# A change to a kernel

A Trainium2 kernel in raw Bass. Each change is traced through the code before it is run; then its result is given, and at the end why.

## The inputs

From the reference program:

~~~python
D_MODEL = 1024
BATCH = 1
SEQ = 256
DEPTH = 2
N_EVEN = (DEPTH + 1) // 2
N_ODD = DEPTH // 2
GLA_HEADS = 4
GLA_DK = 64
GLA_DV = 128
GLA_GATE_RANK = 16
GLA_GATE_TAU = 16.0
GLA_CHUNK = 64
DSA_HEADS = 4
DSA_HEAD_DIM = 128
IDX_HEADS = 8
IDX_DIM = 64
DSA_TOPK = 256
POOL_WINDOWS = (2, 4, 8, 16)
POOL_GROUPS = 4
POOL_CH = 128
SB_HEADS = 4
SB_HEAD_DIM = 128
BLOCK_Q = 128
ROPE_THETA = 10000.0
NORM_EPS = 1e-6
D_FF = ((8 * D_MODEL + 3 * 256 - 1) // (3 * 256)) * 256
AB_SPLITS = (GLA_HEADS * GLA_DK, GLA_HEADS * GLA_DK, GLA_HEADS * GLA_DV, GLA_GATE_RANK,
             GLA_HEADS * GLA_DV,
             DSA_HEADS * DSA_HEAD_DIM, DSA_HEADS * DSA_HEAD_DIM, DSA_HEADS * DSA_HEAD_DIM,
             IDX_HEADS * IDX_DIM, IDX_DIM, IDX_HEADS)
AB_IN = sum(AB_SPLITS)
D_MIX_AB = GLA_HEADS * GLA_DV + DSA_HEADS * DSA_HEAD_DIM
CD_SPLITS = (POOL_GROUPS * POOL_CH, SB_HEADS * SB_HEAD_DIM, SB_HEADS * SB_HEAD_DIM,
             SB_HEADS * SB_HEAD_DIM)
def setup_inputs(seed=0):
    out = dict(first_inputs(seed))
    for name, value in second_inputs(seed + 1).items():
        if name != "x":
            out[name + "_2"] = value
    return out
def setup_inputs(seed=0):
    import zlib
    import numpy as np
    out = dict(_drawn_inputs(seed))
    spreads = {}
    factors = {'gla_gate_b': 8.0,
     'dsa_q_norm': 5.413,
     'dsa_k_norm': 6.76,
     'sb_q_norm': 5.036,
     'sb_k_norm': 4.875,
     'lambda_q1_2': 6.035,
     'lambda_k1_2': 5.227,
     'lambda_q2_2': 2.91,
     'attn_subln_g_2': 4.968,
     'ffn_norm_g_2': 4.506,
     'final_norm_g_2': 2.716}
    for name, (base, spread) in spreads.items():
        noise = np.random.default_rng([zlib.crc32(name.encode()), seed]).standard_normal(out[name].shape)
        drawn = base * np.exp(spread * noise) if base else spread * noise
        out[name] = __import__('jax').numpy.asarray(drawn.astype(out[name].dtype))
    for name, factor in factors.items():
        out[name] = (out[name] * factor).astype(out[name].dtype)
    return out
~~~

## The kernel

This version passes the check below. Parts that the changes do not touch are left out, as marked.

~~~python
import math
import concourse.bass as bass
from concourse import mybir
from concourse.alu_op_type import AluOpType as ALU
F32 = mybir.dt.float32
F32R = mybir.dt.float32r
I32 = mybir.dt.int32
ACT = mybir.ActivationFunctionType
AX = mybir.AxisListType.X
T = 256
M = 16
L = T + M
# ... lines 13 to 21 left out
E_N = 16
CAP = 2 * L // E_N
# ... lines 24 to 27 left out
NP = 64 + CAP
# ... lines 29 to 32 left out
CONSTS = [
    ("ones", 128), ("eps", 1), ("one", 1), ("inv", 2), ("ident", 128), ("before", 128), ("iota", CAP),
# ... lines 35 to 43 left out
    at, out = 0, {}
# ... lines 45 to 51 left out
CFIRST = COFF["ident"][0]
# ... lines 53 to 84 left out
for _e in range(1, E_N):
# ... lines 86 to 128 left out
        self.t, self.full, self.n, self.taken, self.before, self.done = t, full, n, taken, before, done
    def v(self, *shape):
        a = self.t[:, 0:math.prod(shape)]
        if len(shape) == 1:
            return a
        if len(shape) == 2:
            return a.rearrange("p (a b) -> p a b", b=shape[1])
        return a.rearrange("p (a b c) -> p a b c", b=shape[1], c=shape[2])
class Banks:
    def __init__(self, nc):
        self.t = [nc.alloc_psum_tensor(f"P{i}", [128, 512], F32) for i in range(NBANK)]
        self.full = [nc.alloc_semaphore(f"full{i}") for i in range(NBANK)]
        self.taken = [nc.alloc_semaphore(f"taken{i}") for i in range(NBANK)]
        self.n_full, self.n_taken = [0] * NBANK, [0] * NBANK
        self.turn, self.held, self.uses = 0, {}, {}
    def take(self, key, takers=1, hold=False):
# ... lines 145 to 148 left out
        before = self.n_taken[i]
        self.n_full[i] += 1
        self.n_taken[i] += takers
# ... lines 152 to 163 left out
    def v(self, a, b):
        return self.t[:, 0:a * b].rearrange("p (a b) -> p a b", b=b)
# ... lines 166 to 184 left out
        self.t, self.at = t, 0
# ... lines 186 to 210 left out
class Kit:
# ... lines 212 to 307 left out
    def tokens_of(self, e, c):
        return self.ex.XG[:, e % 2, c, :]
# ... lines 310 to 392 left out
class ExpertViews:
    def __init__(self, s):
# ... lines 395 to 399 left out
        self.OH = s.take(3, E_N * CAP)
# ... lines 401 to 403 left out
        s.at = 2432
        self.EX = [s.take(SLOT, at=s.at), s.take(SLOT, at=s.at + SLOT)]
        o = s.at + 2 * SLOT
        self.OG, self.OGT, self.Y = s.take(3, E_N * 64), s.take(8, L), s.take(2, D)
        assert s.at <= o, s.at
        s.at = o
        self.XF = s.take(2, D, at=s.at)
        self.FT = s.take(3, D)
        self.XG = s.take(2, KC, CAP)
        s.at = 14336
        self.EX.append(s.take(SLOT, at=s.at))
        s.at += SLOT
        odd = s.take(16, CAP)
        hidden = s.take(2, 512)
        self.HT, self.SG = hidden[0:CAP], hidden[64:64 + CAP]
        self.XT = s.take(512)
        self.HD = [s.take(16, CAP), odd]
        self.ss, self.fr = s.take(2, 2), s.take(2, 4)
        assert s.at <= 21440, s.at
def pe_bank(nc, k, key, takers=1, hold=False):
    u = k.banks.take(key, takers, hold)
    if u.before:
        nc.tensor.wait_ge(u.taken, u.before)
    return u
def pe_busy(nc, k, u, n, cols=256):
    for _ in range(n):
        nc.tensor.matmul(u.t[:, 0:cols], k.cc("ones"), k.C[:, 0:cols], start=True, stop=True)
def pe_chunk(nc, k, key, wap, j, h, n, hn=None, busy=0):
    u = pe_bank(nc, k, key)
    pe_busy(nc, k, u, busy)
# ... lines 434 to 436 left out
        ins = nc.tensor.matmul(u.t[:, 0:n], wap[:, c, j * 128:(j + 1) * 128], h[:, c, :], start=c == 0, stop=c == KC - 1)
# ... lines 438 to 442 left out
        ins = nc.tensor.matmul(u.t[0:m, :], h[:, c, r:r + m], wap[:, c, :], start=c == 0, stop=c == KC - 1)
# ... lines 444 to 481 left out
        ins = pe.matmul(u.t[:, 0:n], wl[:, m, :], mh[:, m, :], start=False, stop=m == KC - 1)
# ... lines 483 to 501 left out
def pe_ab(nc, k):
    pe, s, v, P, ring = nc.tensor, k.sem, k.ab, k.banks, k.ring
# ... lines 504 to 506 left out
    def ada(i, busy=4):
        w = ring["ada", 0, i]
        u = pe_bank(nc, k, ("ada", i))
        pe_busy(nc, k, u, busy, 128)
# ... lines 511 to 516 left out
    def ada_turned(n, i, busy=2):
        t = P["ada", i]
        u = pe_bank(nc, k, ("ada_t", i))
        pe_busy(nc, k, u, busy, 128)
# ... lines 521 to 542 left out
    un = pe_bank(nc, k, "narrow", takers=2, hold=True)
# ... lines 544 to 554 left out
    u = pe_bank(nc, k, "gate", takers=2)
# ... lines 556 to 558 left out
        ins = pe.matmul(u.t[:, 256 * i:256 * i + 256], v.G1[0:17, i * 128:(i + 1) * 128], k.GUP[0:17, :], start=True, stop=True)
# ... lines 560 to 571 left out
    for i in range(2):
        ins = pe.transpose(u.v(2, 8)[:, i, :], v.IWR[0:8, i * 128:(i + 1) * 128], k.cc("ident")[0:8, 0:8])
# ... lines 574 to 604 left out
    for i in range(2):
        for p in range(2):
            ins = pe.transpose(u.v(2, 2, 128)[:, i, p, :], KDf[:, p, i * 128:(i + 1) * 128], k.cc("ident"))
# ... lines 608 to 678 left out
        per = 512 // nk
# ... lines 680 to 688 left out
    def turned(i):
        LG = v.LG1 if i else v.LG0
        pe.wait_ge(s["softmax"], 4 if i else 8)
        for j in range(i + 1):
            u = pe_bank(nc, k, ("pt", i, j))
            for hd in range(4):
                ins = pe.transpose(u.v(4, 128)[:, hd, :], LG[:, hd, j * 128:(j + 1) * 128], k.cc("ident"))
# ... lines 696 to 715 left out
    turned(1)
    last_gate(0)
    turned(0)
# ... lines 719 to 742 left out
def pe_ffn(nc, k, layer):
    pe, s, v, P = nc.tensor, k.sem, k.ffn[layer], k.banks
# ... lines 745 to 758 left out
    def gate_up_first():
        uses = [pe_bank(nc, k, ("raw", layer, n), takers=2) for n in range(4)]
# ... lines 761 to 810 left out
    for i in range(1, 11):
        gate_up(i)
        if i == 1:
            bb += [pe_bank(nc, k, ("ffn", layer, j), takers=2, hold=True) for j in range(4)]
        down(i - 1)
    down(10)
def pe_cd(nc, k):
    pe, s, v, P, ring = nc.tensor, k.sem, k.cd, k.banks, k.ring
# ... lines 819 to 825 left out
    def first():
        uses = [pe_bank(nc, k, ("sq", j), takers=2) for j in range(4)]
        P.turn = P.held["ffn", 0, 0]
# ... lines 829 to 884 left out
    after = k.cc("after")
# ... lines 886 to 907 left out
def pe_diff(nc, k):
    pe, s, v, P, ring = nc.tensor, k.sem, k.diff, k.banks, k.ring
# ... lines 910 to 925 left out
        P.turn = P.held["ffn", 1, 0]
# ... lines 927 to 993 left out
    def turn_p(hd):
        P0 = v.PB[hd % 2][0]
        for j, (kr, km) in enumerate(TILES):
            u = pe_bank(nc, k, ("turn", hd, j))
            for i, (r, m) in enumerate(TILES):
                if j == 0:
                    pe.wait_ge(s["asoft"], 12 * hd + 4 * i + 4)
                ins = pe.transpose(u.t[0:km, r:r + m], P0[0:m, i, kr:kr + km], k.cc("ident")[0:m, 0:m])
# ... lines 1002 to 1032 left out
    chunk("cx", 3)
    pv(1)
    attend(3)
    chunk("cc", 0)
    turn_p(2)
    subln(1)
    chunk("cc", 1)
    pv(2)
    chunk("cc", 2)
    turn_p(3)
    subln(2)
    chunk("cc", 3)
    pv(3)
    chunk("cb", 0)
    subln(3)
    for j in range(1, 4):
        chunk("cb", j)
    pe.wait_ge(s["onorm"], 4)
    for j in range(4):
        t = P["cb", j]
        pe.wait_ge(t.taken, t.done)
    pe_out_proj(nc, k, "diff", v.MIX, L)
def pe_experts(nc, k):
    pe, s, v, P, ring = nc.tensor, k.sem, k.ex, k.banks, k.ring
    ident, ones = k.cc("ident"), k.cc("ones")
    u = pe_bank(nc, k, "router")
    pe.wait_ge(s["routed"], 1)
    for c in range(KC):
        t, o = P["diff", "out", c], 32 * (c % 4)
        pe.wait_ge(t.taken, t.done)
        a, n = KC * L + SMALL * c, 2 * SMALL if c < 4 else SMALL
        ins = pe.matmul(u.t[o:o + n, 0:L], k.HWC[:, a:a + n], k.X[:, c, :], start=c < 4, stop=c >= 4)
    ins.then_inc(u.full, 1)
    u = pe_bank(nc, k, ("rms", "ffn2"))
    pe.wait_ge(s["squares"], 6 * OUT_STATS.index("ffn2") + 6)
    for i, (r, m) in enumerate(TILES):
        pe.matmul(u.t[:, i:i + 1], k.HWC[:, r:r + 128], ones[:, 0:1], start=i == 0, stop=False, skip_group_check=True)
    pe.wait_ge(s["square"], SQ["ffn2"] + KC)
    for i, (r, m) in enumerate(TILES):
        ins = pe.matmul(u.t[0:m, i:i + 1], k.H[:, KC - 1, r:r + m], ones[:, 0:1], start=False, stop=True, skip_group_check=True)
    ins.then_inc(u.full, 1)
    u = pe_bank(nc, k, "route")
    t = P["router"]
    pe.wait_ge(t.taken, t.done)
    pe.wait_ge(s["sel"], 1)
    for i, (r, m) in enumerate(TILES):
        ins = pe.matmul(u.v(3, 16)[0:m, i, :], v.LG[:, r:r + m], v.SEL, start=True, stop=True)
    ins.then_inc(u.full, 1)
    def turn_tokens(i):
        r, m = TILES[i]
        for half in range(2):
            u = pe_bank(nc, k, ("tokens", i, half))
            for c in range(4):
                ins = pe.transpose(u.t[0:m, c * 128:(c + 1) * 128], k.X[:, half * 4 + c, r:r + m], ident)
            ins.then_inc(u.full, 1)
    turn_tokens(0)
    turn_tokens(1)
    u = pe_bank(nc, k, "affinity")
    for i, (r, m) in enumerate(TILES):
        pe.wait_ge(s["raff"], 2 * i + 2)
        ins = pe.transpose(u.t[0:16, r:r + m], v.AFF[0:m, i, :], ident[0:m, 0:m])
    ins.then_inc(u.full, 1)
    turn_tokens(2)
    u = pe_bank(nc, k, "picked")
    pe_busy(nc, k, u, 11)
    pe.wait_ge(s["rtop"], 10)
    for i, (r, m) in enumerate(TILES):
        ins = pe.transpose(u.v(3, 16)[0:m, i, :], v.WK[0:16, 6 + r:6 + r + m], ident[0:16, 0:16])
    ins.then_inc(u.full, 1)
    u = pe_bank(nc, k, "rank")
    pe_busy(nc, k, u, 1)
    t = P["picked"]
    pe.wait_ge(t.taken, t.done)
    for i, (r, m) in enumerate(TILES):
        for j in range(i + 1):
            km = TILES[j][1]
            lt = k.cc("before")[0:km, 0:m] if j == i else ones[0:km, 0:m]
            ins = pe.matmul(u.v(3, 16)[0:m, i, :], lt, v.MSK[0:km, j, :], start=j == 0, stop=j == i)
    ins.then_inc(u.full, 1)
    for i in range(3):
# ... lines 1113 to 1137 stand in the diff
        for i, (r, m) in enumerate(TILES):
            pe.wait_ge(s["og"], i + 1)
            ins = pe.transpose(u.t[0:NP, r:r + m], v.OG[0:m, i, g * 128:g * 128 + NP], ident[0:m, 0:m])
        ins.then_inc(u.full, 1)
    def gate_up(e, i):
        wg, wu = k.weight_at("g", e, i), k.weight_at("u", e, i)
        u = pe_bank(nc, k, ("egu", e, i))
        pe.wait_ge(wg.sem, wg.n)
        pieces = (e, i) == (E_N - 1, 3)
        if not pieces:
            pe.wait_ge(wu.sem, wu.n)
# ... lines 1149 to 1158 stand in the diff
            ins = pe.matmul(u.t[64:64 + CAP, :], xs, wu.v(KC, 512)[:, c, :], start=c == 0, stop=c == KC - 1)
            if c + 1 in PIECES.get(("g", e, i), ())[1:-1]:
                ins.then_inc(s["first_used"], 1)
        ins.then_inc(u.full, 1)
        wg.left = wu.left = (u.full, u.n)
    def turn_hidden(e, i):
        u = pe_bank(nc, k, ("eturn", e, i))
        t = P["egu", e, i]
        pe.wait_ge(t.taken, t.done)
        for j in range(4):
            ins = pe.transpose(u.t[:, j * CAP:(j + 1) * CAP], v.HT[:, i % 2, j * 128:(j + 1) * 128], ident[0:CAP, 0:CAP])
        ins.then_inc(u.full, 1)
    def down(e, i, u):
        w = k.weight_at("d", e, i)
        pieces = e == E_N - 1 and i >= 2
        if not pieces:
            pe.wait_ge(w.sem, w.n)
        t = P["eturn", e, i]
        pe.wait_ge(t.taken, t.done)
        for c in range(4):
            if pieces and (i == 3 or c % 2 == 0):
                pe.wait_ge(s[f"last{c // 2 if i == 2 else 2 + c}"], 16)
            hs = v.HD[e % 2][:, 4 * i + c, :]
            first, end = i == 0 and c == 0, i == 3 and c == 3
            pe.matmul(u.t[0:CAP, :], hs, w.v(4, 1024)[:, c, 0:512], start=first, stop=end)
            ins = pe.matmul(u.t[64:64 + CAP, :], hs, w.v(4, 1024)[:, c, 512:1024], start=first, stop=end)
            if e == 0 and c < 3:
                ins.then_inc(s["first_used"], 1)
        if i < 3:
            ins.then_inc(s["edown"], 1)
            w.left = (s["edown"], 3 * e + i + 1)
        else:
            ins.then_inc(u.full, 1)
            w.left = (u.full, u.n)
    def combine(g):
        pe.wait_ge(P["eo", 2 * g + 1].taken, P["eo", 2 * g + 1].done)
        pe.wait_ge(P["back", g].taken, P["back", g].done)
        for c in range(KC):
            u = pe_bank(nc, k, ("comb", g, c))
            pe.matmul(u.t[:, 0:L], v.Y[0:NP, g % 2, c * 128:(c + 1) * 128], v.OGT[0:NP, g, :], start=True, stop=True).then_inc(u.full, 1)
    def turn_residual(i):
        t = P["comb", 6, KC - 1]
        pe.wait_ge(t.taken, t.done)
        for half in range(2):
            u = pe_bank(nc, k, ("fin", i, half), hold=True)
            for c in range(4):
                pe.matmul(u.t[:, c * 128:(c + 1) * 128], k.X[:, 4 * half + c, M + 128 * i:M + 128 * i + 128], ident,
                          start=c == 0, stop=False, skip_group_check=True)
    def combine_last():
        t = P["eo", E_N - 1]
        pe.wait_ge(t.taken, t.done)
        pe.wait_ge(P["back", 7].taken, P["back", 7].done)
        for i in range(2):
            for half in range(2):
# ... lines 1213 to 1220 stand in the diff
            back_map(e - 1)
        if e in COMBINE_AT:
            combine(COMBINE_AT[e])
        for i in range(1, 4):
            if e == E_N - 1 and i < 3:
                turn_residual(i - 1)
            gate_up(e, i)
            turn_hidden(e, i - 1)
        u = pe_bank(nc, k, ("eo", e), takers=2, hold=True)
# ... lines 1230 to 1240 stand in the diff
    pe_ab(nc, k)
    pe_ffn(nc, k, 0)
    pe_cd(nc, k)
    pe_ffn(nc, k, 1)
    pe_diff(nc, k)
    pe_experts(nc, k)
def act_table(nc, n):
    nc.scalar.add_instruction(mybir.InstLoadActFuncSet(
        name=nc.get_next_instruction_name(), engine=mybir.EngineType.Activation, act_func_set_id=n, ins=[], outs=[]))
def act_out(nc, u, dst, src, f=ACT.Copy, **kw):
    nc.scalar.wait_ge(u.full, u.n)
    nc.scalar.activation(dst, src, f, **kw).then_inc(u.taken, 1)
def act_rms(nc, k, name, ps, n, a):
    i, s, u = RMS_AT[name], k.sem, k.banks["rms", name]
    nc.scalar.wait_ge(u.full, u.n)
    nc.scalar.activation(a, ps, ACT.Ln, bias=k.cc("eps"), scale=1.0 / n).then_inc(s["ln"], 1)
    nc.scalar.wait_ge(s["ln"], 2 * i + 1)
    nc.scalar.activation(a, a, ACT.Exp, scale=-0.5).then_inc(s["ln"], 1)
def act_stat(nc, k, name, c0):
    act_rms(nc, k, name, k.banks["rms", name].t[:, 0:L - c0], D, k.RS[:, 2, 0:L - c0])
def act_head_square(nc, k, name, m):
    i, h, s, u, a = RMS_AT[name], HEADS.index(name), k.sem, k.banks["rms", name], m[3]
    nc.scalar.wait_ge(u.full, u.n)
    nc.scalar.activation(a, u.t[:, :], ACT.Ln, bias=k.cc("eps"), scale=1.0 / 128).then_inc(s["ln"], 1)
    nc.scalar.activation(m[2], u.t[:, :], ACT.Identity, bias=k.cc("eps"), scale=1.0 / 128).then_inc(u.taken, 1)
    nc.scalar.wait_ge(s["ln"], 2 * i + 1)
    nc.scalar.activation(a, a, ACT.Exp, scale=-0.5).then_inc(s["ln"], 1)
    nc.scalar.wait_ge(s["ln"], 2 * i + 2)
    nc.scalar.activation(m[1], a, ACT.Square).then_inc(s["lnsq"], 1)
def act_head(nc, k, name, m):
    act_rms(nc, k, name, k.banks["rms", name].t[:, :], 128, m[3])
def act_square(nc, k, c0, c, u=None, n=None):
    if u is not None:
        nc.scalar.wait_ge(u.taken, u.done if n is None else n)
    nc.scalar.activation(k.H[:, c, c0:L], k.X[:, c, c0:L], ACT.Square).then_inc(k.sem["square"], 1)
def act_swap(nc, k, dst, src, rows):
    for z in range(0, 128, 2 * rows):
        nc.scalar.activation(dst[z:z + rows], src[z + rows:z + 2 * rows], ACT.Copy).then_inc(k.sem["swap"], 1)
        nc.scalar.activation(dst[z + rows:z + 2 * rows], src[z:z + rows], ACT.Copy).then_inc(k.sem["swap"], 1)
def act_shift(nc, k, name, layer):
    nc.scalar.wait_ge(k.sem["sa"], sa_done(layer, 0))
    for c in range(KC):
        nc.scalar.wait_ge(k.sem["hs"], HS[name] + c + 1)
        h = k.H[:, c, M:L]
        nc.scalar.activation(h, h, ACT.Identity, bias=k.shift(layer, 0)[:, c:c + 1]).then_inc(k.sem["hn"], 1)
def act_ab(nc, k, high):
    act, s, v, P = nc.scalar, k.sem, k.ab, k.banks
    act_table(nc, SET_SILU)
    act.wait_ge(s["cols_in"], 16)
    act.wait_ge(s["czeros"], 1)
    act.activation(k.C32[:, :, 0:1], k.C8.rearrange("p (a b) -> p a b", b=1), ACT.Silu).then_inc(s["cols"], 1)
    act_table(nc, SET_EXP)
    act.wait_ge(s["x"], 16)
    for c in range(KC):
        act_square(nc, k, M, c)
    act_stat(nc, k, "mix0", M)
    for c in range(KC):
        if c % 4 == 0:
            act.wait_ge(s["sa"], 1 + c // 4)
            u = P["ada_t", c // 4]
            act.wait_ge(u.taken, u.done)
        act.wait_ge(s["xr"], c + 1)
        h = k.H[:, c, M:L]
        act.activation(h, h, ACT.Identity, bias=k.shift(0, 0)[:, c:c + 1], scale=k.SA[:, 0, c:c + 1]).then_inc(s["hn"], 1)
    u = P["narrow"]
    act.wait_ge(s["g1one"], 1)
    act_out(nc, u, v.G1[0:16, :], u.t[0:16, 0:T])
    act_out(nc, u, v.IWR[0:8, :], u.t[32:40, 0:T], scale=(8.0 ** -0.5) * (64.0 ** -0.5))
    act_out(nc, P["ik"], v.IK[:, 0, :], P["ik"].t[:, 0:T])
    u = P["gate"]
    act_out(nc, u, v.GT, u.t[:, :], ACT.Abs)
    act.wait_ge(u.taken, u.done - 1)
    act.activation(v.GT, v.GT, ACT.Exp, scale=-1.0).then_inc(s["gate_a"], 1)
    act.wait_ge(s["gate_a"], 1)
    act.activation(v.GT, v.GT, ACT.Ln, bias=k.cc("one")).then_inc(s["gate_a"], 1)
    act_table(nc, SET_SIN)
    act.wait_ge(s["angle"], 10)
    act.activation(flat(v.SIN), v.AN, ACT.Sin).then_inc(s["trig"], 1)
    act.wait_ge(s["angle"], 12)
    act.activation(flat(v.COS), v.AK, ACT.Sin).then_inc(s["trig"], 1)
# ... lines 1321 to 1324 left out
    def chunk(name, j, dst, scale=1.0):
        act_out(nc, P[name, j], dst, P[name, j].t[:, 0:T], scale=scale)
    chunk("iq", 0, v.IQ[:, 0, :])
    act_out(nc, P["iw"], v.IW, P["iw"].v(2, 8))
# ... lines 1329 to 1335 left out
    act_out(nc, u, v.BT.rearrange("p a b -> p (a b)"), u.t[:, :])
# ... lines 1337 to 1351 left out
    for i in range(2):
        act_out(nc, P["gv", i], v.V[:, i, :], P["gv", i].t[:, :])
    act_out(nc, P["kdt"], v.TR[:, 1, :], P["kdt"].t[:, :])
    def relu(i, grp):
# ... lines 1356 to 1358 left out
        for par in range(2):
            u = P["score", i, grp, par]
            act_out(nc, u, v.RL[:, par * 2:par * 2 + 2, 0:nk], u.v(2, nk), ACT.Relu)
# ... lines 1362 to 1370 left out
    for par in range(2):
        act_out(nc, P["gla_o", par], OTv[:, :, par, :], P["gla_o", par].v(2, T))
# ... lines 1373 to 1393 left out
    act_out(nc, P["dv", 0], v.VA[:, 0, :], P["dv", 0].t[:, :])
    for z in range(2):
        act_head_square(nc, k, f"dk{z}", v.norms[z])
    act_out(nc, P["dv", 1], v.VA[:, 1, :], P["dv", 1].t[:, :])
# ... lines 1398 to 1413 left out
    def turned(i):
        for j in range(i + 1):
            o = 8 * (1 - i) + 4 * j
            act_out(nc, P["pt", i, j], v.PT[:, o:o + 4, :], P["pt", i, j].v(4, 128))
    act_head(nc, k, "go0", v.gated[0])
    turned(1)
    act_head(nc, k, "go1", v.gated[1])
    turned(0)
    chunk("gr", 2, v.RL[:, 2, :])
    for i in (1, 0):
        act_out(nc, P["av", i], v.MIX[:, 4:8, i * 128:(i + 1) * 128], P["av", i].v(4, 128))
# ... lines 1425 to 1501 left out
    act, s, v, P = nc.scalar, k.sem, k.ffn[layer], k.banks
# ... lines 1503 to 1548 left out
    act, s, v, P = nc.scalar, k.sem, k.cd, k.banks
# ... lines 1550 to 1557 left out
    act, s, v, P = nc.scalar, k.sem, k.diff, k.banks
# ... lines 1559 to 1567 left out
def act_cd(nc, k, high):
    act, s, v, P = nc.scalar, k.sem, k.cd, k.banks
    act_stat(nc, k, "mix1", M)
    act_shift(nc, k, "mix1", 1)
    def chunk(name, j, dst):
        act_out(nc, P[name, j], dst, P[name, j].t[:, 0:T])
# ... lines 1574 to 1634 left out
    act_out(nc, P["sv", 0], v.V[:, 0, :], P["sv", 0].t[:, :])
# ... lines 1636 to 1639 left out
    act_out(nc, P["sv", 1], v.V[:, 1, :], P["sv", 1].t[:, :])
    for g in range(4):
        act_out(nc, P["pooled", g], v.MIX[:, g, :], P["pooled", g].t[:, 0:T], scale=k.vv("pool_scale", g, g + 1))
    for hd in range(4):
        act_out(nc, P["values", hd], v.MIX[:, 4 + hd, :], P["values", hd].t[:, 0:T])
# ... lines 1645 to 1653 left out
def act_diff(nc, k, split):
    act, s, v, P = nc.scalar, k.sem, k.diff, k.banks
    act_stat(nc, k, "mix2", 0)
    act_out(nc, P["lam"], v.LM[:, 2:4], P["lam"].t[:, 0:2], ACT.Exp)
    def chunk(name, j, dst):
        act_out(nc, P[name, j], dst, P[name, j].t[:, 0:L])
    def rows(i):
        r, m = TILES[i]
        act_out(nc, P["v2", i], v.V[0:m, i, :], P["v2", i].t[0:m, :], scale=v.RT[0:m, i:i + 1])
# ... lines 1663 to 1672 left out
    def turn_p(hd):
# ... lines 1674 to 1676 left out
        for j, (kr, km) in enumerate(TILES):
            act_out(nc, P["turn", hd, j], v.AT[0:km, hd % 2, j, :], P["turn", hd, j].t[0:km, 0:L])
    def pv(hd):
        u = P["pv", hd]
        act_out(nc, u, v.OT[:, hd, :], u.t[:, 0:L])
# ... lines 1682 to 1686 left out
        act_rms(nc, k, f"sl{hd}", P["rms", f"sl{hd}"].t[:, 0:L], 128, v.bufs[hd % 2][:, 3, 0:L])
    for j in range(4):
        chunk("q2", j, v.Q[:, j, :])
        split.upto(NSPLIT + j + 1)
    for j in range(4):
        chunk("k2", j, v.K[:, j, :])
        split.upto(NSPLIT + j + 5)
    u = P["rt"]
    act.wait_ge(u.full, u.n)
    act.activation(v.RT[:, 0:2], u.t[:, 0:2], ACT.Copy).then_inc(s["rooted_t"], 1)
    act.activation(v.RT[0:16, 2:3], u.t[0:16, 2:3], ACT.Copy).then_inc(u.taken, 1)
    act.wait_ge(s["rooted_t"], 1)
    act.wait_ge(u.taken, u.done)
    rows(0)
    attend(0)
    rows(1)
    rows(2)
    split.upto(16)
    attend(1)
    split.upto(17)
    chunk("cx", 0, v.CX[:, 0, :])
    split.upto(18)
    turn_p(0)
    chunk("cx", 1, v.CX[:, 1, :])
    split.upto(19)
    act.wait_ge(s["drope"], 7)
    pv(0)
    split.upto(20)
    attend(2)
    chunk("cx", 2, v.CX[:, 2, :])
    split.upto(21)
    turn_p(1)
    subln(0)
    chunk("cx", 3, v.CX[:, 3, :])
    split.upto(22)
    act.wait_ge(s["drope"], 8)
    pv(1)
    attend(3)
    turn_p(2)
    split.upto(23)
    subln(1)
    pv(2)
    split.upto(24)
    turn_p(3)
    subln(2)
    pv(3)
    subln(3)
    act.wait_ge(*k.split_left[18])
    act_out_high(nc, k, "diff", 0)
    for c in range(3):
        act.wait_ge(s["onorm"], c + 1)
        act_mix_high(nc, k, "diff", v.MIX, c)
    act.wait_ge(*k.split_left[22])
    act_out_high(nc, k, "diff", 1)
    act.wait_ge(s["onorm"], 4)
    act_mix_high(nc, k, "diff", v.MIX, 3)
    for j in range(4):
        u = P["cb", j]
        act.wait_ge(u.taken, u.done)
        act_mix_high(nc, k, "diff", v.MIX, 4 + j)
    act.wait_ge(*k.split_left[23])
    act_out_high(nc, k, "diff", 2)
    for c in range(KC):
        act_out_next(nc, k, "diff", c)
        act_square(nc, k, 0, c, P["diff", "out", c])
def act_experts(nc, k):
    act, s, v, P = nc.scalar, k.sem, k.ex, k.banks
    act_out(nc, P["router"], v.LG, P["router"].t[:, 0:L])
    act_rms(nc, k, "ffn2", P["rms", "ffn2"].t[:, 0:3], D, v.RQ[:, 2, :])
    u, roots = P["route"], v.RQ[:, 0, :]
    act.wait_ge(u.full, u.n)
    act.wait_ge(s["rscaled"], 1)
    for i, (r, m) in enumerate(TILES):
        act.activation(v.AFF[0:m, i, :], u.v(3, 16)[0:m, i, :], ACT.Exp, bias=v.mx[0:m, i:i + 1], scale=roots[0:m, i:i + 1],
                       accum_out=v.sm[0:m, i:i + 1]).then_inc(s["rexp"] if i < 2 else u.taken, 1)
    def turn_tokens(i):
        m = TILES[i][1]
        for half in range(2):
            act_out(nc, P["tokens", i, half], v.FT[0:m, i, half * 512:half * 512 + 512], P["tokens", i, half].t[0:m, :],
                    scale=roots[0:m, i:i + 1])
# ... lines 1767 to 1774 stand in the diff
        if 4 * e + i >= 2:
            t = P["egu", e, i - 2] if i >= 2 else P["egu", e - 1, i + 2]
            act.wait_ge(t.taken, t.done)
        act.activation(v.SG[:, i % 2, :], u.t[0:CAP, :], ACT.Silu).then_inc(s["esilu"], 1)
    act_table(nc, SET_SILU)
    pick(0)
    for e in range(E_N):
        gate(e, 0)
        if 1 <= e <= 8:
            act_out(nc, P["back", e - 1], v.OGT[0:NP, e - 1, :], P["back", e - 1].t[0:NP, 0:L])
# ... lines 1785 to 1792 stand in the diff
        u, g, r = P["eo", e], e // 2, 64 * (e % 2)
        act.wait_ge(u.full, u.n)
        if e == 0:
            act.wait_ge(s["yzero"], 1)
        if g >= 2:
            t = P["comb", g - 2, KC - 1]
            act.wait_ge(t.full, t.n)
        act.activation(v.Y[r:r + CAP, g % 2, 0:512], u.t[0:CAP, :], ACT.Copy).then_inc(u.taken, 1)
    def squares(i, half):
        u, n = P["fin", i, half], 2 * i + half
        act.wait_ge(u.full, u.n)
        act.activation(k.HWC[:, 512 * n:512 * n + 512], u.t[:, :], ACT.Square, accum_out=v.ss[:, i, half:half + 1]).then_inc(u.taken, 1)
    def root(i):
        a = v.fr[:, i, 1:2]
        act.wait_ge(s["fin_rs"], 5 * i + 1)
        act.activation(a, v.fr[:, i, 0:1], ACT.Ln, bias=k.cc("eps"), scale=1.0 / D).then_inc(s["fin_root"], 1)
        act.wait_ge(s["fin_root"], 2 * i + 1)
        act.activation(a, a, ACT.Exp, scale=-0.5).then_inc(s["fin_root"], 1)
    def final(i):
        x = v.XF[:, i, 512:1024]
        act.wait_ge(s["weighed"], 2 * i + 2)
        act.wait_ge(s["fin_rs"], 5 * i + 5)
        act.activation(x, x, ACT.Identity, scale=v.fr[:, i, 3:4]).then_inc(s["final_a"], 1)
    squares(0, 0)
    squares(0, 1)
    squares(1, 0)
    root(0)
    squares(1, 1)
    root(1)
    final(0)
    final(1)
def scalar_program(nc, k):
    high, split = [ActHigh(nc, k, layer) for layer in range(2)], ActSplit(nc, k)
    act_ab(nc, k, high[0])
    act_ffn(nc, k, 0, high[0], split)
    act_cd(nc, k, high[1])
    act_ffn(nc, k, 1, high[1], split)
    act_diff(nc, k, split)
    act_experts(nc, k)
def dve_rms_begin(nc, k, name, ps, n, r, v, a):
    i, s, u = RMS_AT[name], k.sem, k.banks["rms", name]
    nc.vector.wait_ge(s["ln"], 2 * i + 1)
    nc.vector.tensor_scalar(v, ps, 1.0 / n, EPS, ALU.mult, ALU.add).then_inc(u.taken, 1)
    nc.vector.wait_ge(s["ln"], 2 * i + 2)
    nc.vector.tensor_tensor(r, a, a, ALU.mult).then_inc(s["rs"], 1)
def dve_rms_end(nc, k, name, r, v, a):
    i, s, u = RMS_AT[name], k.sem, k.banks["rms", name]
    nc.vector.wait_ge(u.taken, u.done)
    nc.vector.wait_ge(s["rs"], rms_done(name) - 2)
    nc.vector.scalar_tensor_tensor(out=v, in0=v, scalar=-0.5, in1=r, op0=ALU.mult, op1=ALU.mult).then_inc(s["rs"], 1)
    nc.vector.wait_ge(s["rs"], rms_done(name) - 1)
    nc.vector.scalar_tensor_tensor(out=r, in0=v, scalar=1.5, in1=a, op0=ALU.add, op1=ALU.mult).then_inc(s["rs"], 1)
def dve_rms(nc, k, name, ps, n, r, v, a):
    dve_rms_begin(nc, k, name, ps, n, r, v, a)
    dve_rms_end(nc, k, name, r, v, a)
def rms_done(name):
    n = RMS_AT[name] + 1
    return 3 * n - sum(x in HEADS for x in RMS[:n])
def dve_stat(nc, k, name, c0):
    n = L - c0
    dve_rms(nc, k, name, k.banks["rms", name].t[:, 0:n], D, k.RS[:, 0, 0:n], k.RS[:, 1, 0:n], k.RS[:, 2, 0:n])
def dve_heads(nc, k, name, bufs, src, weight):
    def begin(z):
        m, n = bufs[z], f"{name}{z}"
        dve_rms_begin(nc, k, n, k.banks["rms", n].t[:, :], 128, m[1], m[2], m[3])
    def end(z):
        m, n, x = bufs[z], f"{name}{z}", src[:, 512 * z:512 * z + 512]
        dve_rms_end(nc, k, n, m[1], m[2], m[3])
        nc.vector.wait_ge(k.sem["rs"], rms_done(n))
        nc.vector.scalar_tensor_tensor(out=x, in0=x, scalar=weight, in1=m[1], op0=ALU.mult, op1=ALU.mult).then_inc(k.sem["norm"], 1)
    begin(0)
    end(0)
    begin(1)
    end(1)
def dve_heads_refine(nc, k, name, bufs, src, weight, *half):
    s, dve = k.sem, nc.vector
    for z in half:
        n, x = f"{name}{z}", src[:, 512 * z:512 * z + 512]
        u, r, v, a = k.banks["rms", n], bufs[z][1], bufs[z][2], bufs[z][3]
        dve.wait_ge(u.taken, u.done)
# ... lines 1873 to 1929 left out
    s, done = k.sem, 6 * OUT_STATS.index(stat)
# ... lines 1931 to 1970 left out
    dve, s, v, P = nc.vector, k.sem, k.ab, k.banks
# ... lines 1972 to 2062 left out
    at = [0]
# ... lines 2064 to 2126 left out
        per = 512 // nk
# ... lines 2128 to 2184 left out
    dve, s, v, P = nc.vector, k.sem, k.ffn[layer], k.banks
# ... lines 2186 to 2250 left out
    dve, s, v, P = nc.vector, k.sem, k.cd, k.banks
# ... lines 2252 to 2327 left out
def dve_diff(nc, k, split):
    dve, s, v, P = nc.vector, k.sem, k.diff, k.banks
# ... lines 2330 to 2425 left out
    rope("q2", v.Q, 1, 2)
    split.upto(9)
    rope("q2", v.Q, 2, 3)
    rope("q2", v.Q, 3, 4)
    split.upto(11)
    rope("k2", v.K, 0, 5)
    split.upto(12)
    rope("k2", v.K, 1, 6)
    split.upto(13)
    rope("k2", v.K, 2, 7)
    rope("k2", v.K, 3, 8)
    split.upto(14)
    attend(0)
    attend(1)
    split.upto(16)
    attend(2)
    split.upto(18)
    subln(0)
    split.upto(19)
    attend(3)
    gated(0)
    split.upto(20)
    subln(1)
    gated(1)
    split.upto(22)
    convolve(0)
    gated(2)
    split.upto(23)
    convolve(1)
    subln(2)
    gated(3)
    split.upto(24)
    convolve(2)
    convolve(3)
    convolved(0)
    subln(3)
    for j in range(1, 4):
        convolved(j)
    groups = k.cc("ident").rearrange("p (g e) -> p e g", e=32)[:, 0:16, :]
    dve.tensor_reduce(k.ex.SEL, groups, AX, ALU.add).then_inc(s["sel"], 1)
    dve_mix_low(nc, k, "diff", v.MIX, *range(KC))
    dve_out_low(nc, k, "diff", 0)
    dve_out_proj(nc, k, "diff", L, 0, None, "ffn2")
def dve_experts(nc, k):
    dve, s, v, P = nc.vector, k.sem, k.ex, k.banks
    u, t, roots = P["route"], P["rms", "ffn2"], v.RQ[:, 0, :]
    dve_rms_begin(nc, k, "ffn2", t.t[:, 0:3], D, roots, v.RQ[:, 1, :], v.RQ[:, 2, :])
    dve.wait_ge(u.full, u.n)
    dve.wait_ge(s["wkzero"], 2)
    for a, b, m in ((0, 2, 128), (2, 3, TILES[2][1])):
        dve.tensor_reduce(v.mx[0:m, a:b], u.v(3, 16)[0:m, a:b, :], AX, ALU.max, negate=True).then_inc(s["rmax"], 1)
    dve_rms_end(nc, k, "ffn2", roots, v.RQ[:, 1, :], v.RQ[:, 2, :])
    dve.wait_ge(s["rs"], rms_done("ffn2"))
    dve.wait_ge(s["rmax"], 2)
    dve.tensor_tensor(v.mx, v.mx, roots, ALU.mult).then_inc(s["rscaled"], 1)
    for i, (r, m) in enumerate(TILES):
        if i < 2:
            dve.wait_ge(s["rexp"], i + 1)
        else:
            dve.wait_ge(u.taken, u.done)
        dve.reciprocal(v.sm[0:m, i:i + 1], v.sm[0:m, i:i + 1]).then_inc(s["raff"], 1)
        dve.wait_ge(s["raff"], 2 * i + 1)
        dve.tensor_scalar(v.AFF[0:m, i, :], v.AFF[0:m, i, :], v.sm[0:m, i:i + 1], None, ALU.mult).then_inc(s["raff"], 1)
    u = P["affinity"]
    dve.wait_ge(u.full, u.n)
    dve.tensor_copy(v.WK[0:16, 6:6 + L], u.t[0:16, 0:L]).then_inc(u.taken, 1)
    dve.wait_ge(u.taken, u.done)
    for n in range(5):
        if n:
            dve.wait_ge(s["rtop"], 2 * n)
        dve.max(v.m8[0:16, :], v.WK[0:16, :]).then_inc(s["rtop"], 1)
        dve.wait_ge(s["rtop"], 2 * n + 1)
        dve.match_replace(v.WK[0:16, :], v.m8[0:16, :], v.WK[0:16, :], -1.0).then_inc(s["rtop"], 1)
    u = P["picked"]
    dve.wait_ge(u.full, u.n)
    for i, (r, m) in enumerate(TILES):
        dve.tensor_scalar(v.MSK[0:m, i, :], u.v(3, 16)[0:m, i, :], 0.0, None, ALU.is_lt).then_inc(s["rmask"] if i < 2 else u.taken, 1)
    t, u = u, P["rank"]
    dve.wait_ge(u.full, u.n)
    dve.wait_ge(t.taken, t.done)
# ... lines 2506 to 2521 stand in the diff
                                         op0=ALU.add, op1=ALU.mult).then_inc(s["rank"] if i < 2 else u.taken, 1)
                if i < 2:
                    dve.wait_ge(s["rank"], i + 1)
                else:
                    dve.wait_ge(u.taken, u.done)
            o = v.OH[0:m, i, a * CAP:b * CAP].rearrange("p (e s) -> p e s", s=CAP)
# ... lines 2528 to 2536 stand in the diff
        if n >= 2:
            t = P["eturn", e, i - 2] if i >= 2 else P["eturn", e - 1, i + 2]
            dve.wait_ge(t.full, t.n)
        dve.tensor_tensor(v.HT[:, i % 2, :], u.t[64:64 + CAP, :], v.SG[:, i % 2, :], ALU.mult).then_inc(u.taken, 1)
    def turned(e, i):
        u = P["eturn", e, i]
        dve.wait_ge(u.full, u.n)
        if e >= 2 and i == 0:
            t = P["eo", e - 2]
            dve.wait_ge(t.full, t.n)
        dve.tensor_copy(v.HD[e % 2][:, 4 * i:4 * i + 4, :], u.v(4, CAP)).then_inc(u.taken, 1)
    def combine(g):
        for c in range(KC):
            u = P["comb", g, c]
            dve.wait_ge(u.full, u.n)
            if c == 0:
                t = P["diff", "out", KC - 1] if g == 0 else P["comb", g - 1, KC - 1]
                dve.wait_ge(t.taken, t.done)
            dve_residual(nc, k, u, u.t[:, 0:L], c, 0, None)
    for e in range(E_N):
        hidden(e, 0)
        if e in COMBINE_AT:
            combine(COMBINE_AT[e])
        for i in range(1, 4):
            hidden(e, i)
            turned(e, i - 1)
        turned(e, 3)
        if e < E_N - 1:
            pick(e + 1)
            gather_picks(e + 1)
        u, g, r = P["eo", e], e // 2, 64 * (e % 2)
        dve.wait_ge(u.full, u.n)
        if e == 0:
            dve.wait_ge(s["yzero"], 1)
        if g >= 2:
            t = P["comb", g - 2, KC - 1]
            dve.wait_ge(t.full, t.n)
        dve.tensor_copy(v.Y[r:r + CAP, g % 2, 512:1024], u.t[64:64 + CAP, :]).then_inc(u.taken, 1)
    def weighed(i, half):
        u = P["fin", i, half]
        dve.wait_ge(u.taken, u.done)
        dve.tensor_tensor(v.XF[:, i, half * 512:half * 512 + 512], u.t[:, :], k.CB[:, half * 512:half * 512 + 512], ALU.mult).then_inc(s["weighed"], 1)
    def sums(i):
        f, n = v.fr[:, i, :], 5 * i
        for half in range(2):
            u = P["fin", i, half]
            dve.wait_ge(u.taken, u.done)
        dve.tensor_tensor(f[:, 0:1], v.ss[:, i, 0:1], v.ss[:, i, 1:2], ALU.add).then_inc(s["fin_rs"], 1)
        dve.wait_ge(s["fin_rs"], n + 1)
        dve.tensor_scalar(f[:, 2:3], f[:, 0:1], 1.0 / D, EPS, ALU.mult, ALU.add).then_inc(s["fin_rs"], 1)
    def root(i):
        f, n = v.fr[:, i, :], 5 * i
        dve.wait_ge(s["fin_root"], 2 * i + 2)
        dve.tensor_tensor(f[:, 3:4], f[:, 1:2], f[:, 1:2], ALU.mult).then_inc(s["fin_rs"], 1)
        dve.wait_ge(s["fin_rs"], n + 3)
        dve.scalar_tensor_tensor(out=f[:, 2:3], in0=f[:, 2:3], scalar=-0.5, in1=f[:, 3:4], op0=ALU.mult, op1=ALU.mult).then_inc(s["fin_rs"], 1)
        dve.wait_ge(s["fin_rs"], n + 4)
        dve.scalar_tensor_tensor(out=f[:, 3:4], in0=f[:, 2:3], scalar=1.5, in1=f[:, 1:2], op0=ALU.add, op1=ALU.mult).then_inc(s["fin_rs"], 1)
    def final(i):
        x = v.XF[:, i, 0:512]
        dve.wait_ge(s["weighed"], 2 * i + 1)
        dve.wait_ge(s["fin_rs"], 5 * i + 5)
        dve.tensor_scalar(x, x, v.fr[:, i, 3:4], None, ALU.mult).then_inc(s["final_d"], 1)
    dve.wait_ge(s["fin_in"], 16)
    weighed(0, 0)
    sums(0)
    weighed(0, 1)
    weighed(1, 0)
    root(0)
    sums(1)
    final(0)
    weighed(1, 1)
    root(1)
    final(1)
def vector_program(nc, k):
    low, split = [DveLow(nc, k, layer) for layer in range(2)], DveSplit(nc, k)
    dve_ab(nc, k, low[0])
    dve_ffn(nc, k, 0, low[0], split)
    dve_cd(nc, k, low[1])
    dve_ffn(nc, k, 1, low[1], split)
# ... lines 2617 to 2621 left out
    pool, s, v, P = nc.gpsimd, k.sem, k.ab, k.banks
# ... lines 2623 to 2651 left out
    pool, s, v, P = nc.gpsimd, k.sem, k.cd, k.banks
# ... lines 2653 to 2657 left out
    pool, s, v, P = nc.gpsimd, k.sem, k.diff, k.banks
# ... lines 2659 to 2671 left out
def pool_experts(nc, k):
    pool, s, v, P = nc.gpsimd, k.sem, k.ex, k.banks
# ... lines 2674 to 2683 left out
    for i, (r, m) in enumerate(TILES):
        o = v.OH[0:m, i, :].rearrange("p (e s) -> p e s", s=CAP)
        af = v.AFF[0:m, i, :].rearrange("p (e a) -> p e a", a=1).to_broadcast([m, E_N, CAP])
        pool.tensor_tensor(v.OG[0:m, i, :].rearrange("p (e s) -> p e s", s=64)[:, :, 0:CAP], o, af, ALU.mult).then_inc(s["og"], 1)
# ... lines 2688 to 2697 left out
def sync_program(nc, k):
    sp, s, A, P = nc.sync, k.sem, k.A, k.banks
# ... lines 2700 to 2772 left out
    for tiles, left in REFILLS:
# ... lines 2774 to 2787 left out
    for e in range(E_N):
        if e:
            for i in range(4):
                for x in "gu":
                    if (x, e, i) not in PIECES_OF and (x, e, i) != ("u", E_N - 1, 3):
# ... lines 2793 to 2796 left out
        if e == E_N - 1:
# ... lines 2798 to 2802 left out
        for i in range(4):
            if e and (e < E_N - 1 or i < 2) and ("d", e, i) not in PIECES_OF:
                beside_ring("d", e, i)
    for i, n, first in ((2, 2, 0), (3, 4, 2)):
        w = k.ring["d", E_N - 1, i]
        sp.wait_ge(*w.prev.left)
        for c in range(n):
            a, b = SLOT // n * c, SLOT // n * (c + 1)
            sp.dma_start(w.t[:, a:b], A["w_down_2"][E_N - 1, i][:, a:b]).then_inc(s[f"last{first + c}"], 16)
# ... lines 2812 to 2825 left out
def constants(names):
# ... lines 2827 to 2830 left out
    c["ident"] = np.eye(128, dtype=f)
# ... lines 2832 to 2843 left out
    same = (p[:, None] // 64) == (p[None, :] // 64)
# ... lines 2845 to 2863 left out
    c["iota"] = np.broadcast_to(np.arange(1, CAP + 1, dtype=f), (128, CAP))
# ... lines 2865 to 2874 left out
    def columns(a, starts, n=512):
# ... lines 2876 to 2930 left out
~~~

## The check

Each version is built for the chip and then run in the instruction-level simulator with its race detector on. The run must end, and the outputs must be finite and agree with the reference within bounds. A version can fail by a data race, a semaphore race, a deadlock, NaN or inf, wrong values, a read of memory that it has not written, or a refusal by the build. The simulator fills memory that was never written with NaN and refuses most reads of bytes that still belong to an earlier tile. The race detector takes semaphore waits and drains, with what follows from them, as order. Queue order serves between TensorE's matmuls and transposes, except in the row-tile case below; on another engine it does not order a compute instruction's write after an earlier compute instruction's read, whatever the distance. It also counts as data races, when nothing orders them, two engines on one PSUM bank and 32-partition quadrant, reads included; two matmuls from different row tiles of one tiling mode into one bank and quadrant; and two Pool instructions in which different Q7 cores both read or both write the same 16 partitions, the cores being counted from each operand's start partition. A wait on an engine's compute instruction covers its earlier compute instructions. Most reads of SBUF or PSUM bytes last written under another tensor's name are refused, padding included.

## Change 1, to the kernel above

~~~diff
--- before.py
+++ after.py
@@ -1113,25 +1113,27 @@
         for half in range(2):
             t = P["tokens", i, half]
             pe.wait_ge(t.taken, t.done)
-    def pick(e):
-        u = pe_bank(nc, k, ("picks", e), takers=2)
-        if e == 0:
+    def pick(e, half):
+        u = pe_bank(nc, k, ("picks", e, half), takers=2)
+        if (e, half) == (0, 0):
             pe_busy(nc, k, u, 1)
         for i, (r, m) in enumerate(TILES):
             pe.wait_ge(s["onehot"], i + 1 + 3 * min(e, 1))
-            for half in range(2):
-                ins = pe.matmul(u.t[64 * half:64 * half + CAP, :], v.OH[0:m, i, e * CAP:(e + 1) * CAP],
-                                v.FT[0:m, i, half * 512:half * 512 + 512], start=i == 0, stop=i == 2)
+            for q in range(2):
+                o = 512 * half + 256 * q
+                ins = pe.matmul(u.t[64 * q:64 * q + CAP, 0:256], v.OH[0:m, i, e * CAP:(e + 1) * CAP],
+                                v.FT[0:m, i, o:o + 256], start=i == 0, stop=i == 2)
         ins.then_inc(u.full, 1)
-    def turn_picks(e):
-        t = P["picks", e]
-        for half in range(2):
-            u, r = pe_bank(nc, k, ("turned", e, half)), 64 * half
-            if half == 0:
-                pe_busy(nc, k, u, 2 if e == 0 else 0)
+    def turn_picks(e, half):
+        t = P["picks", e, half]
+        for q in range(2):
+            u, r = pe_bank(nc, k, ("turned", e, 2 * half + q)), 64 * q
+            if q == 0:
+                pe_busy(nc, k, u, 1 if (e, half) == (0, 0) else 0)
                 pe.wait_ge(t.taken, t.done)
-            for c in range(4):
-                ins = pe.transpose(u.v(4, CAP)[:, c, :], v.XT[r:r + CAP, c * 128:(c + 1) * 128], ident[r:r + CAP, r:r + CAP])
+            for c in range(2):
+                o = 256 * half + 128 * c
+                ins = pe.transpose(u.v(2, CAP)[:, c, :], v.XT[r:r + CAP, o:o + 128], ident[r:r + CAP, r:r + CAP])
             ins.then_inc(u.full, 1)
     def back_map(g):
         u = pe_bank(nc, k, ("back", g))
@@ -1149,10 +1151,12 @@
         if (e, i) == (0, 0):
             pe_busy(nc, k, u, 1)
         for c in range(KC):
+            if (e, i) == (0, 0) and c == 1:
+                turn_picks(0, 1)
             if pieces and c % 4 == 0:
                 pe.wait_ge(s[f"lastu{c // 4}"], 16)
-            if i == 0 and c % 4 == 0:
-                t = P["turned", e, c // 4]
+            if i == 0 and c % 2 == 0:
+                t = P["turned", e, c // 2]
                 pe.wait_ge(t.taken, t.done)
             xs = k.tokens_of(e, c)
             pe.matmul(u.t[0:CAP, :], xs, wg.v(KC, 512)[:, c, :], start=c == 0, stop=c == KC - 1)
@@ -1213,8 +1217,9 @@
                 u = P["fin", i, half]
                 pe.matmul(u.t[:, :], v.OGT[0:NP, 7, M + 128 * i:M + 128 * i + 128], v.Y[0:NP, 1, half * 512:half * 512 + 512],
                           start=False, stop=True, skip_group_check=True).then_inc(u.full, 1)
-    pick(0)
-    turn_picks(0)
+    pick(0, 0)
+    pick(0, 1)
+    turn_picks(0, 0)
     for e in range(E_N):
         gate_up(e, 0)
         if 1 <= e <= 8:
@@ -1230,11 +1235,13 @@
         down(e, 0, u)
         turn_hidden(e, 3)
         if e < E_N - 1:
-            pick(e + 1)
+            pick(e + 1, 0)
+            pick(e + 1, 1)
         for i in range(1, 4):
             down(e, i, u)
             if i == 2 and e < E_N - 1:
-                turn_picks(e + 1)
+                turn_picks(e + 1, 0)
+                turn_picks(e + 1, 1)
         P.drop(("eo", e))
     combine_last()
 def tensor_program(nc, k):
@@ -1767,8 +1774,9 @@
     for i in range(3):
         turn_tokens(i)
     def pick(e):
-        u = P["picks", e]
-        act_out(nc, u, v.XT[0:CAP, :], u.t[0:CAP, :])
+        for half in range(2):
+            u = P["picks", e, half]
+            act_out(nc, u, v.XT[0:CAP, 256 * half:256 * half + 256], u.t[0:CAP, 0:256])
     def gate(e, i):
         u = P["egu", e, i]
         act.wait_ge(u.full, u.n)
@@ -1785,8 +1793,9 @@
         for i in range(1, 4):
             gate(e, i)
         if e < E_N - 1:
-            t = P["turned", e, 1]
-            act.wait_ge(t.full, t.n)
+            for q in range(4):
+                t = P["turned", e, q]
+                act.wait_ge(t.full, t.n)
             pick(e + 1)
         else:
             act_table(nc, SET_EXP)
@@ -2506,16 +2515,19 @@
     def weighed_by(n, part, m):
         return v.GAIN[:, n * part:n * (part + 1)].rearrange("p (a b) -> p a b", b=1).to_broadcast([128, n, m])
     def pick(e):
-        u = P["picks", e]
+        for half in range(2):
+            take_pick(e, half)
+    def take_pick(e, half):
+        u = P["picks", e, half]
         dve.wait_ge(u.full, u.n)
-        dve.tensor_copy(v.XT[64:64 + CAP, :], u.t[64:64 + CAP, :]).then_inc(u.taken, 1)
+        dve.tensor_copy(v.XT[64:64 + CAP, 256 * half:256 * half + 256], u.t[64:64 + CAP, 0:256]).then_inc(u.taken, 1)
     def gather_picks(e):
-        for half in range(2):
-            u = P["turned", e, half]
+        for q in range(4):
+            u = P["turned", e, q]
             dve.wait_ge(u.full, u.n)
-            dve.tensor_tensor(v.XG[:, e % 2, 4 * half:4 * half + 4, :], u.v(4, CAP), weighed_by(4, half, CAP),
+            dve.tensor_tensor(v.XG[:, e % 2, 2 * q:2 * q + 2, :], u.v(2, CAP), weighed_by(2, q, CAP),
                               ALU.mult).then_inc(u.taken, 1)
-    for a, b in ((0, 1), (1, E_N)):
+    def one_hot(a, b):
         for i, (r, m) in enumerate(TILES):
             if a == 0:
                 dve.scalar_tensor_tensor(out=v.SV[0:m, i, :], in0=u.v(3, 16)[0:m, i, :], scalar=1.0, in1=v.MSK[0:m, i, :],
@@ -2528,9 +2540,11 @@
             io = k.cc("iota")[0:m, :].rearrange("p (a s) -> p a s", a=1).to_broadcast([m, b - a, CAP])
             sv = v.SV[0:m, i, a:b].rearrange("p (e a) -> p e a", a=1).to_broadcast([m, b - a, CAP])
             dve.tensor_tensor(o, io, sv, ALU.is_equal).then_inc(s["onehot"], 1)
+    one_hot(0, 1)
     pick(0)
     dve.wait_ge(s["routed"], 2)
     gather_picks(0)
+    one_hot(1, E_N)
     def hidden(e, i):
         u, n = P["egu", e, i], 4 * e + i
         dve.wait_ge(s["esilu"], n + 1)
~~~

### Trace

1. The hunks in order.
- H1 (TensorE `pick`, `turn_picks`): `("picks", e, half)` becomes two bank uses per expert, outputs `[64q:64q+34, 0:256]`; `("turned", e, 2*half+q)` becomes four uses of shape `v(2, CAP)`; reads `OH`, `FT`, `XT`; wait on `onehot` unchanged.
- H2 (`gate_up`): `turn_picks(0, 1)` is issued inside group `("egu",0,0)` at c == 1; waits on `turned` c//2 at even c.
- H3, H4: call order `pick(0,0)`, `pick(0,1)`, `turn_picks(0,0)`; both halves for later experts.
- H5, H6 (ScalarE): two copies into `XT[0:34]`; waits on four `turned.full`.
- H7 (VectorE): two copies into `XT[64:98]`; four gathers into `XG`; `one_hot(a, b)` becomes a function.
- H8: `one_hot(1, E_N)` moves after `gather_picks(0)`.

2. Constants: L = 272, CAP = 2·272//16 = 34, `TILES` has three entries, KC = 8 as `D`/128 and `range(4)` per half imply.

3. Layout. pick(e, half, q) reads FT columns o = 512·half + 256·q: 0, 256, 512, 768. They land in `XT` rows 64q, columns 256·half onward. `turn_picks` reads `XT[64q.., 256·half+128c]`, which is FT column 512·half+256q+128c, chunk 4·half+2q+c. With Q = 2·half+q this is chunk 2Q+c, and the gather writes `XG[:, e%2, 2Q:2Q+2]`. `weighed_by(2, Q)` takes `GAIN[:, 2Q:2Q+2]`. Indices agree for Q = 0 (chunks 0,1) through Q = 3 (chunks 6,7).

4. PSUM flags in `pick`. q = 0 writes partitions 0–33 (quadrants 0,1), q = 1 writes 64–97 (quadrants 2,3). The Trainium skill, page "PSUM — Partial Sum Buffer", says a first matmul clears bits only in the quadrants it writes, so the two groups stay independent. ScalarE reads 0–33 and VectorE 64–97: different quadrants, no collision. Each q of `turn_picks` takes its own bank, so row tiles 0 and 64 never share one directly.

5. H2, the transposes inside the open `egu` group. They write other banks and leave the bits of `egu` alone, unless `take` returns the `egu` bank itself. Sequence from `pick(0,0)`: picks00, picks01, turned0, turned1, egu00, turned2, turned3; the two new uses follow egu00 directly in turn. The body of `take` and NBANK are left out. `P["turned",0,1]` at c = 2 and `P["turned",0,2]` at c = 4 are all taken by then.

6. Deadlock for expert 0? TensorE `pick(0,·)` waits `onehot` ≥ 1,2,3, given by `one_hot(0,1)`. VectorE copies both halves, then gathers Q = 0,1 after `turned` full. TensorE at c = 0 waits turned0.taken, at c = 1 issues `turn_picks(0,1)`, waiting picks01.taken, which both engines give before any gather. VectorE gathers Q = 2,3. `one_hot(1,16)` follows, then `hidden(0,0)`. `pick(1,·)` waits `onehot` ≥ 4..6 far later. `back_map` needs `og` from GpSimd, whose wait lines are left out; VectorE reaches `one_hot(1,16)` without needing `back_map`. No cycle here.

7. Bank turnover for later experts, with `("eo", e)` held. Takes: eturn(e,3), picks×2, turned×4, egu(e+1,0). A reused bank waits for its earlier takers. With seven rotating banks turned Q=3 sits six takes after eturn(e,3), whose VectorE copy precedes `pick(e+1)`. At e = 14 no `fin` bank is held yet. ScalarE's `pick(e+1)` waits on `turned e` fulls, all issued earlier; each later increment of those semaphores sits behind `pe_bank`'s taken wait. The exact count rests on unseen lines, but no printed line makes a cycle.

8. `XT` reuse. VectorE's pick(e+1) follows its gather waits on all four turned(e) fulls; ScalarE waits for them in H6. TensorE reads after `picks.taken`. `XG[(e+1)%2]` was last read by `gate_up(e-1,3)`, covered by VectorE's waits on later TensorE fulls. These close.

9. H8, what did the removed position give? Before, `one_hot(1,16)` ran straight after `one_hot(0,1)`. It reads `SV`, ordered by the `rank`/`u.taken` waits in the a == 0 branch, still earlier on the same engine. It writes `OH[0:m, i, 34:544]`. Now the write comes after `gather_picks(0)`. Does anything between use those bytes? `OH` is taken before `s.at = 2432`; `XT`, `XG` lie beyond 14336 or near `FT`. No overlap is visible in the printed offsets.

10. Does `one_hot` use a changed `u`? It closes over `u` of `dve_experts`, which is `P["rank"]` from `t, u = u, P["rank"]`. `take_pick` and `gather_picks` bind `u` locally; `pick` only calls `take_pick`. The a = 1 branch does not use `u`. Closed.

11. Readers of `OH` against the moved write. TensorE `pick(0,·)` reads columns 0:34 only, disjoint from 34:544. GpSimd reads all of `OH[0:m, i, :]`; its waits are in the left-out lines 2674–2683. The increment numbering of `onehot` is unchanged (1–3, then 4–6), so a wait on a count keeps its meaning. TensorE reads GpSimd's `OG` writes after `og` ≥ i+1.

12. Semaphore race on `onehot`: only VectorE increments it, in queue order; counts 4,5,6 name the same instructions. `routed` ≥ 2 now precedes `one_hot(1,16)`, only adding order.

13. Stale bytes. `pe_busy` in `pick(0,0)` writes columns 0:256 of all partitions with `start=True`; the following starts clear the bits and overwrite 0:256. Reads cover only written rows and columns: `u.v(2, CAP)` is 68 columns, both transposes write them across 128 partitions. `XT` rows 0–33 and 64–97, columns 0–511, are all written before reading.

14. Row-tile conflict across uses. The q = 1 transposes use row tile 64 with 34 rows; a bank reused later is separated by `full` then `taken` waits, so order is by semaphore. For expert 0, `pe_busy` falls in the q = 0 bank as before; half 1 has none. The `egu` matmuls use full 128 rows into another bank.

15. `WAR` by ScalarE and VectorE on the `picks` banks: `takers=2` matches one increment from each engine per half; `turned` has one taker, VectorE, four times per expert. Counts agree.

16. Weighing. No printed line gives a fault. The riskiest new access is the transposes of `turn_picks(0, 1)` inside the open `egu` group, closed by `pe.wait_ge(t.taken, t.done)` on picks01 and by their own `pe_bank` uses; next is the delayed `OH` write read by GpSimd under waits that are left out. A bank-rotation deadlock or a race there remains possible. The forecast is a pass.

Verdict before the run: it passes the check (chance of passing: 77 in 100).

### Result

The version passed the check. It also gave the right result on a Trainium2 chip.

## Why change 1 passed

A near version failed with a data race:

~~~text
PsumBankConflict: PSUM bank conflict (core 0): PE WRITE(P3) and the earlier PE WRITE(P3) both use PSUM bank 3, partitions 0-31, and nothing orders them: the earlier instruction is PE instruction #5026 and engine PE is only synchronized with PE instructions through #5017. PSUM collision: two Tensor Engine matmuls from different row tiles (stationary operands at SBUF partitions 0 and 64, tiling mode 64x128) write the same PSUM bank quadrant (partitions 0-127 and 0-127) without ordering. The PE array runs different row tiles of one tiling mode concurrently; on trn2 this is NRT error 1004 (PSUM_COLLISION) at 4 or more fp32 columns per matmul and silently wrong sums at 1-2 columns.
[cut]
~~~

From that version to this one:

~~~diff
--- before.py
+++ after.py
@@ -1126,12 +1126,14 @@
         ins.then_inc(u.full, 1)
     def turn_picks(e, half):
-        t, u = P["picks", e, half], pe_bank(nc, k, ("turned", e, half))
-        if (e, half) == (0, 0):
-            pe_busy(nc, k, u, 1)
-        pe.wait_ge(t.taken, t.done)
-        for c in range(4):
-            r, o = 64 * (c // 2), 256 * half + 128 * (c % 2)
-            ins = pe.transpose(u.v(4, CAP)[:, c, :], v.XT[r:r + CAP, o:o + 128], ident[r:r + CAP, r:r + CAP])
-        ins.then_inc(u.full, 1)
+        t = P["picks", e, half]
+        for q in range(2):
+            u, r = pe_bank(nc, k, ("turned", e, 2 * half + q)), 64 * q
+            if q == 0:
+                pe_busy(nc, k, u, 1 if (e, half) == (0, 0) else 0)
+                pe.wait_ge(t.taken, t.done)
+            for c in range(2):
+                o = 256 * half + 128 * c
+                ins = pe.transpose(u.v(2, CAP)[:, c, :], v.XT[r:r + CAP, o:o + 128], ident[r:r + CAP, r:r + CAP])
+            ins.then_inc(u.full, 1)
     def back_map(g):
         u = pe_bank(nc, k, ("back", g))
@@ -1154,6 +1156,6 @@
             if pieces and c % 4 == 0:
                 pe.wait_ge(s[f"lastu{c // 4}"], 16)
-            if i == 0 and c % 4 == 0:
-                t = P["turned", e, c // 4]
+            if i == 0 and c % 2 == 0:
+                t = P["turned", e, c // 2]
                 pe.wait_ge(t.taken, t.done)
             xs = k.tokens_of(e, c)
@@ -1792,6 +1794,7 @@
             gate(e, i)
         if e < E_N - 1:
-            t = P["turned", e, 1]
-            act.wait_ge(t.full, t.n)
+            for q in range(4):
+                t = P["turned", e, q]
+                act.wait_ge(t.full, t.n)
             pick(e + 1)
         else:
@@ -2520,8 +2523,8 @@
         dve.tensor_copy(v.XT[64:64 + CAP, 256 * half:256 * half + 256], u.t[64:64 + CAP, 0:256]).then_inc(u.taken, 1)
     def gather_picks(e):
-        for half in range(2):
-            u = P["turned", e, half]
+        for q in range(4):
+            u = P["turned", e, q]
             dve.wait_ge(u.full, u.n)
-            dve.tensor_tensor(v.XG[:, e % 2, 4 * half:4 * half + 4, :], u.v(4, CAP), weighed_by(4, half, CAP),
+            dve.tensor_tensor(v.XG[:, e % 2, 2 * q:2 * q + 2, :], u.v(2, CAP), weighed_by(2, q, CAP),
                               ALU.mult).then_inc(u.taken, 1)
     def one_hot(a, b):
~~~

The weak place is `turn_picks`. After the change, each `half` of `XT` holds data on rows 0–33 and rows 64–97, so its four transposes come from two row tiles, `r = 64 * q`. The deciding rule is in the check and in the Trainium skill, page "PSUM — Partial Sum Buffer": TensorE writes from different row tiles of one tiling mode into one bank and quadrant run concurrently, and queue order does not separate them. The message agrees.

The near version took one bank, `pe_bank(nc, k, ("turned", e, half))`, and looped `r = 64 * (c // 2)`: c = 0,1 from partition 0, c = 2,3 from partition 64, all writing 128 partitions, with no wait between. The message names SBUF partitions 0 and 64, tiling mode 64x128, bank 3; it gives no number to the later write; #5026 and that write are likely c = 1 and c = 2.

The passing version calls `pe_bank(nc, k, ("turned", e, 2 * half + q))` inside the q loop, so each row tile has its own bank use; a reused bank waits on `u.taken`, which follows `u.full`. The kernel before the change was protected alike: `r = 64 * half`, one bank per half. The other hunks follow the four uses: `c // 2` waits, four `full` waits, gathers into `XG[..., 2 * q:2 * q + 2, :]`.

The trace in hindsight. Steps 4 and 14 decided it: one bank per q keeps row tiles 0 and 64 apart. Step 16 ranked the open `egu` group as riskier than this.

In step 7 the count "six takes after eturn(e,3)" holds, but "seven rotating banks" is a guess, since NBANK and `take` are left out. Step 16's word on picks01 stands. 

Steps 5, 6, 7, 9 and 11 rested on left-out lines: bank rotation, the offsets before `s.at = 2432`, and the GpSimd waits before `OG`. The pass settles the rotation deadlock and the delayed `OH` write for the checker; the chip run gave the right result.

To carry over. When a change moves TensorE operands to a different start partition (0 versus 64, under 128 rows), list for each PSUM bank use which row tiles write it, transposes included; two row tiles of one tiling mode that write the same quadrant need separate banks, or a wait or an explicit drain between them.
